# A change to a kernel

A Trainium2 kernel in raw Bass. Each change is traced through the code before it is run; then its result is given, and at the end why.

## The inputs

From the reference program:

~~~python
D_MODEL = 1024
BATCH = 1
SEQ = 256
DEPTH = 1
MEM_LEN = 256
POOL_WINDOWS = (2, 4, 8, 16)
POOL_GROUPS = 4
POOL_GROUP_DIM = D_MODEL // 8
POOL_DIM = POOL_GROUPS * POOL_GROUP_DIM
MLA_HEADS = 8
QK_NOPE_DIM = 128
QK_ROPE_DIM = 64
V_HEAD_DIM = 128
Q_LORA_RANK = 384
KV_LORA_RANK = 256
MLA_V_DIM = MLA_HEADS * V_HEAD_DIM
ROPE_THETA = 10000.0
Q_BLOCK = 128
XATTN_HEADS = 4
XATTN_HEAD_DIM = 128
XATTN_DIM = XATTN_HEADS * XATTN_HEAD_DIM
N_BRANCHES = 3
IN_SPLIT_SIZES = (POOL_DIM, Q_LORA_RANK, KV_LORA_RANK, QK_ROPE_DIM, XATTN_DIM, N_BRANCHES * D_MODEL)
D_IN = sum(IN_SPLIT_SIZES)
N_GROUPS = 4
EXPERTS_PER_GROUP = 8
N_EXPERTS = N_GROUPS * EXPERTS_PER_GROUP
TOP_K = 2
D_EXPERT = D_MODEL // 4
MOE_BLOCK = 128
RMS_EPS = 1e-6
NEG_INF = -1e30
N_HEADS = 16
HEAD_DIM = D_MODEL // N_HEADS
N_MIXERS = 2
CHUNK = 64
LEFT_CHUNKS = 8
BAND = (LEFT_CHUNKS + 1) * CHUNK
REL_CLIP = 128
N_REL = (CHUNK - 1) + REL_CLIP + 1
N_A_LAYERS = (DEPTH + N_MIXERS - 1) // N_MIXERS
def setup_inputs(seed=0):
    out = dict(first_inputs(seed))
    for name, value in second_inputs(seed + 1).items():
        if name != "x":
            out[name + "_2"] = value
    return out
def setup_inputs(seed=0):
    import zlib
    import numpy as np
    out = dict(_drawn_inputs(seed))
    spreads = {}
    factors = {'gate_b': 3.337,
     'mem_norm_g': 2.777,
     'b_router_group': 8.0,
     'b_router_expert': 2.71,
     'g_post_mix_2': 3.501,
     'g_pre_ffn_2': 3.595,
     'g_post_ffn_2': 4.84}
    for name, (base, spread) in spreads.items():
        noise = np.random.default_rng([zlib.crc32(name.encode()), seed]).standard_normal(out[name].shape)
        drawn = base * np.exp(spread * noise) if base else spread * noise
        out[name] = __import__('jax').numpy.asarray(drawn.astype(out[name].dtype))
    for name, factor in factors.items():
        out[name] = (out[name] * factor).astype(out[name].dtype)
    return out
~~~

## The kernel

This version passes the check below. Parts that the changes do not touch are left out, as marked.

~~~python
from contextlib import ExitStack
import numpy as np
import concourse.bass as bass
from concourse import mybir
F = mybir.dt.float32
FR = mybir.dt.float32r
I32 = mybir.dt.int32
ALU = mybir.AluOpType
ACT = mybir.ActivationFunctionType
AX = mybir.AxisListType.X
P = 128
RAW = 8
DENSE = 5
EXT = 10
BIG = 4
PIECES = 4
AHEAD = 3
FILL_X = 2
# ... lines 19 to 25 stand in the diff
EPS = 1e-6
MAGIC = 12582912.0
ABSENT = 3.0e38
TAKEN = 2.0e38
PI_IN = 3.1415925
TWO_PI_1 = 6.28125
TWO_PI_2 = float(np.float32(2 * np.pi - 6.28125))
TWO_PI_3 = float(2 * np.pi - 6.28125 - float(np.float32(2 * np.pi - 6.28125)))
C_ID, C_TRI, C_ONE, C_MASK, C_IOTA, C_RANK, C_INVF, C_END = np.cumsum([0, 128, 128, 1, 256, 32, 4, 32]).tolist()
G_MIX, G_MEM, G_Q, G_KV, G_POOL, G_MIX2, G_FFN2, G_ROUTE, G_FIN, G_EXP, G_END = np.cumsum([0, 8, 8, 3, 2, 4, 8, 8, 8, 8, 8]).tolist()
# ... lines 36 to 60 left out
    def up(self, name, *key):
        if name not in self.sems:
            self.sems[name] = self.semaphore("p_" + name.replace(" ", "_"))
        n = self.count[name] = self.count.get(name, 0) + 1
        assert self.real or (name, key) not in self.value, (name, key)
        self.value[name, key] = n
        self.latest = (self.sems[name], n)
        return self.sems[name], 1
    def at(self, name, *key):
        return (self.sems[name], self.value[name, key]) if self.real else (None, 1)
    def own(self):
        return self.latest
class Counting:
    engine = None
# ... lines 75 to 81 left out
        self.unit, self.first, self.rows, self.k0, self.last = unit, first, rows, k0, last
class Weights:
# ... lines 84 to 86 left out
    def split(self, key, *srcs, k0=0, total=None):
        self.run.setdefault(key, [])
        self.total[key] = total or sum(s.shape[1] for s in srcs)
        for src in srcs:
            k, n = src.shape[1], int(np.prod(src.shape[2:]))
            per = max(1, 1024 // n)
            for a in range(0, k, per):
                rows = min(per, k - a)
                self.run[key].append(len(self.pieces))
                self.pieces.append(Piece(len(self.units), a, rows, k0, k0 + rows == self.total[key]))
                k0 += rows
            self.units.append((src, (k, n), True))
    def whole(self, key, src):
        self.raws[key], self.key[len(self.units)] = len(self.units), key
        self.units.append((src, tuple(src.shape[1:]), False))
    def plan(self):
        freed = [u for u in range(self.dense_end) if self.units[u][2]]
        self.slot, self.before, self.nth = [0] * self.dense_end, [None] * self.dense_end, []
# ... lines 105 to 130 left out
        for z, (src, _, _) in zip(self.slot, self.units):
# ... lines 132 to 134 left out
        for q, p in enumerate(self.pieces):
            self.final[p.unit] = q
def weights(w_in, w_uq, w_uk, w_uv, pool_w, w_mem_kv, w_br_pool, w_br_mla, w_br_mem, w_out, w_gate_e, w_up_e,
            w_down_e, w_qkv, w_o, w_gate, w_up, w_down, cst_pool):
    wt = Weights()
# ... lines 140 to 147 stand in the diff
    wt.split("pool", *rows4(w_in[0], 0, 512))
    uq = w_uq[0].rearrange("(k p) (h c) -> p k h c", p=P, h=8)
    wt.split("uqr", uq[:, :, :, 128:192])
    wt.whole("poolc", cst_pool.rearrange("p (k n) -> p k n", k=8))
    wt.whole("poolw", pool_w[0].rearrange("g c d -> c g d"))
    for a in range(2):
        wt.split(("uqn", a), uq[:, :, 4 * a:4 * a + 4, 0:128])
# ... lines 155 to 171 left out
    wt.dense_end, wt.dense_pieces = len(wt.units), len(wt.pieces)
# ... lines 173 to 176 left out
    wt.expert_end = len(wt.units)
# ... lines 178 to 191 left out
def whole(steps):
    for _ in steps:
        pass
def beside(main, fill, n):
    for _ in main:
        for _ in range(n):
            next(fill, None)
def build(nc, x, mem, positions, w_in, gate_b, w_uq, w_uk, w_uv, pool_w, w_mem_kv, w_br_pool, w_br_mla,
          w_br_mem, w_out, w_gate_e, w_up_e, w_down_e, w_qkv, w_o, w_gate, w_up, w_down,
          gvec, grow, w_route, b_route, rel_ext, cst, cst_pool, out, force_general=False):
# ... lines 202 to 206 left out
def program(nc, ctx, x, mem, positions, gate_b, gvec, grow, w_route, b_route, rel_ext, cst, out, wt,
            w_gate_e, w_up_e, w_down_e, force_general):
    def sb(name, shape, dt=F):
        return ctx.enter_context(nc.sbuf_tensor(name, shape, dt))
    def sem(name):
        return ctx.enter_context(nc.semaphore(name))
    points = Points(sem)
    up, at, own = points.up, points.at, points.own
    bank = [ctx.enter_context(nc.psum_tensor(f"ps{i}", [P, 512], F)) for i in range(8)]
    raw = sb("raw", [P, RAW, 2048])
    with ExitStack() as rounded:
        wh, wl, fra, frb = (rounded.enter_context(nc.sbuf_tensor(n, s, FR)) for n, s in (
            ("wh", [P, PIECES, 1024]), ("wl", [P, PIECES, 1024]), ("fra", [P, 8192]), ("frb", [P, 4096])))
    ext = sb("ext", [P, EXT, 2048])
    hT = [fra[:, a:a + 2048].rearrange("p (t n) -> p t n", t=8) for a in (0, 2048)]
    mT = [fra[:, a:a + 2048].rearrange("p (t n) -> p t n", t=8) for a in (4096, 6144)]
# ... lines 223 to 227 left out
    X = sb("X", [P, 2, 1024])
    H = sb("H", [P, 2, 1024])
    junk = sb("junk", [P, 1024])
    C = sb("C", [P, C_END])
    G = sb("G", [P, G_END])
    st = sb("st", [P, 96])
    big = sb("big", [P, 9984])
    S3 = sb("S3", [P, 3, 512])
    cs = sb("cs", [P, 2, 2, 32])
    posi = sb("posi", [P, 2], I32)
# ... lines 238 to 240 left out
    S = [S3[:, i, :] for i in range(3)]
    scr = S3[:, 0:2, :].rearrange("p a n -> p (a n)")
    PT = [junk[:, 0:512], junk[:, 512:1024]]
    PT4 = [big[:, 8192 + 384 * z:8576 + 384 * z] for z in range(4)]
    ident = C[:, C_ID:C_ID + P]
    half = st[:, 88:90]
    posf = st[:, 92:94]
    cosb, sinb = cs[:, 0, :, :], cs[:, 1, :, :]
    def rms(name):
        k = st[:, RMS[name]:RMS[name] + 8]
        return k[:, 0:4], k[:, 4:8]
# ... lines 252 to 256 left out
    xkT = big[:, 0:1024].rearrange("p (t n) -> p t n", t=4)
    xv = big[:, 1024:2048].rearrange("p (t n) -> p t n", t=2)
    xqT = big[:, 2048:3072].rearrange("p (t n) -> p t n", t=4)
    krT = [big[:, 4352 + 256 * a:4608 + 256 * a] for a in range(2)]
    qrT = big[:, 4864:5888].rearrange("p (t n) -> p t n", t=4)
    qnT = big[:, 5888:7936].rearrange("p (t n) -> p t n", t=8)
    knT = big[:, 7936:9984].rearrange("p (t n) -> p t n", t=8)
    vv = H
    lat = big[:, 5888:6656].rearrange("p (i n) -> p i n", i=2)
# ... lines 266 to 272 stand in the diff
    pT = gb[:, 0, :].rearrange("p (g n) -> p g n", g=4)
    gbt = [gb[:, 0, 0:512], gb[:, 0, 512:1024]]
    gts = [[gb[:, 1, 0:512], gb[:, 1, 512:1024]], [S[0], S[1]]]
    wr = junk[:, 512:800].rearrange("p (k n) -> p k n", k=8)
    brow = rt[:, 16:52]
    x1T = big[:, 512:2560].rearrange("p (t n) -> p t n", t=8)
# ... lines 279 to 298 left out
    tri, ones = C[:, C_TRI:C_TRI + P], C[:, C_ONE:C_ONE + 1].to_broadcast([P, P])
# ... lines 300 to 317 left out
    def piece_view(q):
        p = wt.pieces[q]
        return slot_view(p.unit)[:, p.first:p.first + p.rows, :]
    s_slot = [sem(f"s_slot{z}") for z in range(RAW + EXT + BIG + 1)]
    def landed(u):
        return s_slot[wt.slot[u]], wt.nth[u]
    def released(u):
        if wt.units[u][2]:
# ... lines 326 to 332 stand in the diff
    last = {key: run[-1] for key, run in wt.run.items()}
    LATE = wt.dense_pieces
    branches = [(br, c) for br in (0, 2, 1) for c in range(2)]
    f_go, f_w, f_t, f_h, f_g, f_s, f_a, f_y, f_end, f_done = (
        sem(n) for n in ("f_go", "f_w", "f_t", "f_h", "f_g", "f_s", "f_a", "f_y", "f_end", "f_done"))
    limit = -1 if force_general else CAP
    rr = rms("pre")[1][:, 2:4]
    krow = rt[:, 64:320]
    diag = rt[:, 320:576]
    turned_rows = [S[i].rearrange("p (k n) -> p k n", k=4) for i in range(2)]
# ... lines 343 to 350 stand in the diff
    def pooled(g):
        return at("taken", "poolc") if g == 3 else at("pooled", g)
    def mixed_at(h):
        return at("taken", "poolw") if h == 3 else at("mixed", h)
    def sync(e, real):
        def fetch(u):
            if wt.before[u] is not None:
                e.wait_ge(*released(wt.before[u]))
            src, dst = wt.units[u][0], slot_view(u)
            if len(src.shape) == 4:
                for a in range(src.shape[1]):
                    e.dma_start(dst[:, a, :].rearrange("p (b c) -> p b c", b=src.shape[2]), src[:, a]).then_inc(
                        s_slot[wt.slot[u]], 16)
            else:
                e.dma_start(dst, src).then_inc(s_slot[wt.slot[u]], 16)
        def load(name, dst, src):
            e.dma_start(dst, src).then_inc(s_load[name], 16)
        def gate_bias(n):
# ... lines 369 to 372 left out
                e.wait_ge(*at("biased", n - 2, 1))
            if n == 4:
                e.wait_ge(*at("values", "m", 7))
# ... lines 376 to 389 stand in the diff
            return wt.pieces[wt.run[key][0]].unit
        def expert(n):
            if n == 3:
                e.wait_ge(*at("values", "m", 7))
            if n == 6:
                e.wait_ge(*at("piece", last["br", 2, 1]))
# ... lines 396 to 398 left out
            if n == 10:
                e.wait_ge(*at("piece", last["br", 1, 1]))
            if n == 16:
                e.wait_ge(*at("piece", wt.half_use))
            if n == 18:
                e.wait_ge(*at("piece", last["out", 1]))
# ... lines 405 to 453 left out
    def tensor(e, real):
        tenant = {}
        def enter(b, *freed):
            if tenant.get(b):
                e.wait_ge(*at(*tenant[b]))
            tenant[b] = freed
        def warm(n, b, src=None):
            src = C if src is None else src
            enter(b)
            for _ in range(n):
                e.matmul(bank[b][:, 0:P], src[:, 0:P], src[:, 0:P], start=True, stop=True)
        def turn(name, src, nt, banks, ready, freed="lo", only=None):
            n = 0
            for a in range(0, nt, 4) if only is None else only:
                for i in range(2):
                    k = min(4, nt - a)
                    b = banks[n]
                    n += 1
                    enter(b, freed, name, a, i)
                    for point in ready[i]:
                        e.wait_ge(*point)
# ... lines 475 to 480 stand in the diff
            return t
        def tokens(key, d, y, freed, ready=(), later=()):
            yh, yl = y
            cols = wt.units[wt.pieces[wt.run[key][0]].unit][1][1]
            for q in wt.run[key]:
                p = wt.pieces[q]
                h, l = halves(q)
                for point in ready if p.k0 == 0 else later if p.k0 == 4 else ():
                    e.wait_ge(*point)
                e.wait_ge(*at("wl", q))
                if p.k0 == 0:
                    enter(2 * d, *freed, 0)
                order = [(kk, i) for kk in range(p.rows) for i in range(2)]
                for kk, i in sorted(order, key=lambda s: s[1]) if p.last else order:
                    if (p.k0 + kk, i) == (0, 1):
                        enter(2 * d + 1, *freed, 1)
                    k, sl = p.k0 + kk, slice(P * i, P * i + P)
                    t = two_term(bank[2 * d + i][:, 0:cols], ((yh[:, k, sl], h[:, kk]), (yl[:, k, sl], h[:, kk]),
                                                              (yh[:, k, sl], l[:, kk])), k == 0, k == wt.total[key] - 1)
                    if p.last and (kk, i) == (p.rows - 1, 0):
                        t.then_inc(*up("piece", q, 0))
                t.then_inc(*up("piece", q))
                yield
        def features(key, b0, y, freed, ready=(), later=(), row=None):
            yh, yl = y
            m = wt.units[wt.pieces[wt.run[key][0]].unit][1][1] // P
            for q in wt.run[key]:
                p = wt.pieces[q]
                h, l = halves(q)
                for point in ready if p.k0 == 0 else later if p.k0 == 4 else ():
                    e.wait_ge(*point)
                e.wait_ge(*at("wl", q))
                for kk in range(p.rows):
                    if row:
                        e.wait_ge(*at(*row, p.k0 + kk))
                    for j in range(m):
                        k, sl = p.k0 + kk, slice(P * j, P * j + P)
                        if k == 0 and j % 2 == 0:
                            enter(b0 + j // 2, *freed, j // 2)
                        t = two_term(bank[b0 + j // 2][:, 256 * (j % 2):256 * (j % 2) + 256],
                                     ((h[:, kk, sl], yh[:, k]), (h[:, kk, sl], yl[:, k]), (l[:, kk, sl], yh[:, k])),
                                     k == 0 and j % 2 == 0, k == wt.total[key] - 1, check=False)
                t.then_inc(*up("piece", q))
                yield
        def attention(name, heads, scores, columns, values):
            for step in range(heads + 3):
                if step < heads:
                    scores(step, 4)
                if 0 <= step - 2 < heads:
# ... lines 530 to 532 left out
                    for n, c in enumerate(columns):
                        t = e.transpose(bank[5][:, P * n:P * n + P], S[h % 3][:, c:c + P], ident)
                    t.then_inc(*up("turned", name, h))
                if step >= 3:
                    values(step - 3)
# ... lines 538 to 553 stand in the diff
                             stop=True)
            t.then_inc(*up("scores", "x", h))
        def x_values(h):
            enter(6 + h % 2, "finished", "x", h)
# ... lines 558 to 562 left out
        def latents():
# ... lines 564 to 571 left out
            e.wait_ge(*at("kr turns"))
# ... lines 573 to 625 left out
        def branch(n, y, ready, d=0):
# ... lines 627 to 661 left out
        for _ in range(2):
# ... lines 663 to 666 left out
        for _ in range(2):
            next(out[0])
        turn("merged", merged, 8, (6, 7), [[at("merged", 5, 1)], []], only=(4,))
        for _ in range(2):
# ... lines 671 to 781 left out
        def quarter(c):
            first = dict(ready=[at("lo", "pre", 0, 1)], later=[at("lo", "pre", 4, 1)]) if c == 0 else {}
# ... lines 784 to 827 left out
        def wide(q, acc, freed, y, first, final, ready):
            h, l = halves(q)
            e.wait_ge(*ready)
            e.wait_ge(*at("wl", q))
            for i in range(2):
                for c in range(2):
# ... lines 834 to 837 left out
                    t = two_term(bank[2 * c + i][:, :], ((a, wh_), (b, wh_), (a, wl_)), first, final)
                    if final and (i, c) != (1, 1):
                        t.then_inc(*up("piece", q, i, c))
            t.then_inc(*up("piece", q))
# ... lines 842 to 853 stand in the diff
        fill = other_quarters()
        for step, _ in enumerate(pairs()):
            if step < 12:
                for _ in range(FILL_B[step]):
                    next(fill)
            if step in TILE_AT:
                o_tile(TILE_AT[step])
# ... lines 861 to 873 stand in the diff
                     c == 10 and k == 1, at("al", c))
        for c in range(12):
            if c < 11:
                whole(features(("fg", c), 4 + 2 * (c % 2), hT, ("scaled gate", c), row=("lo", "ffn") if c == 0 else None))
                whole(features(("fu", c), 5 + 2 * (c % 2), hT, ("a", c)))
# ... lines 879 to 909 left out
    def scalar(e, real):
        split, limit_q = [0], [LATE]
        def split_to(n):
            while split[0] <= min(n, limit_q[0] - 1):
                q = split[0]
                p = wt.pieces[q]
                if p.first == 0:
                    e.wait_ge(*landed(p.unit))
                if q == LATE:
                    for u in under_split.values():
                        e.wait_ge(*released(u))
                if q >= PIECES:
                    e.wait_ge(*at("piece", q - PIECES))
                e.copy(halves(q)[0], piece_view(q)).then_inc(*up("wh", q))
                split[0] += 1
        def stream(key):
            for q in wt.run[key]:
                split_to(q + AHEAD)
                yield
        def square(acc, part, scratch, *point, scale=1.0):
            e.activation(scratch[:, 0:part.shape[-1]], part, ACT.Square, scale=scale, accum_out=acc).then_inc(
                *up("squared", *point))
        def keep(dst, b, key, *point):
            e.wait_ge(*key)
            e.copy(dst, b).then_inc(*up("kept", *point))
        def two(b):
            return bank[b][:, :].rearrange("p (j n) -> p j n", j=2)
        def high(name, dst, nt, banks, gcol, only=None):
            n = 0
            for a in range(0, nt, 4) if only is None else only:
                for i in range(2):
                    k = min(4, nt - a)
                    v = bank[banks[n]][:, 0:k * P].rearrange("p (k n) -> p k n", k=k)
                    n += 1
                    o = dst[:, a:a + k, P * i:P * i + P]
                    e.wait_ge(*at("turn", name, a, i))
                    if gcol is None:
                        t = e.copy(o, v)
                    else:
# ... lines 949 to 954 stand in the diff
                    h = step - 2
                    e.wait_ge(*at("turned", name, h))
                    e.copy(to[h % len(to)][:, 0:width], bank[b][:, 0:width]).then_inc(*up("PT", name, h))
# ... lines 958 to 969 left out
        def x_exps(h):
            e.wait_ge(*at("maximum", "x", h))
            for i in range(2):
                t = e.activation(S[h % 3][:, 256 * i:256 * i + 256], bank[4][:, 256 * i:256 * i + 256], ACT.Exp,
                                 bias=mx(h)[:, i:i + 1], scale=float(128 ** -0.5), accum_out=sums(h)[0][:, i:i + 1])
            t.then_inc(*up("exp", "x", h))
        def finish(name, dst):
            def take(h):
# ... lines 978 to 998 stand in the diff
        for j in range(2):
            keep(xqT[:, 2 * j:2 * j + 2, :], two(j), at("piece", last["xq"]), "xq", j)
        def latents():
            yield from stream("qd")
            for i in range(2):
                e.wait_ge(*(at("piece", last["qd"], 0) if i == 0 else at("piece", last["qd"])))
# ... lines 1005 to 1011 left out
            for i in range(2):
                e.wait_ge(*at("piece", last["kvd"]))
                e.wait_ge(*at("squared", "q", 1) if i == 0 else own())
# ... lines 1015 to 1018 left out
            for i in range(2):
                for j in range(2):
                    t = e.activation(ck[0][:, j, P * i:P * i + P], bank[6][:, 256 * i + P * j:256 * i + P * j + P], ACT.Copy,
                                     scale=G[:, G_KV + j:G_KV + j + 1])
# ... lines 1023 to 1079 left out
        for _ in range(2):
# ... lines 1081 to 1084 left out
        for _ in range(2):
            next(out[0])
        high("merged", mo[0], 8, (6, 7), None, only=(4,))
        for _ in range(2):
# ... lines 1089 to 1098 left out
        for i in range(2):
            e.activation(H[:, i, :].rearrange("p (k c) -> p k c", k=8), X[:, i, :].rearrange("p (c k) -> p k c", k=8), ACT.Copy,
                         scale=rms("h2")[1][:, i:i + 1]).then_inc(*up("h2", i))
# ... lines 1102 to 1173 left out
        for step, _ in enumerate(attention("r", 16, 384, causal_exps("r"), r_finish, 6, PT4)):
# ... lines 1175 to 1179 left out
            if step in TILE_AT:
                k = TILE_AT[step]
                split_to(wt.run["o", k // 2][k % 2] + AHEAD)
        q_o = wt.run["o", 3][1]
        for i in range(2):
            for c in range(2):
                e.wait_ge(*(at("piece", q_o) if (i, c) == (1, 1) else at("piece", q_o, i, c)))
# ... lines 1187 to 1196 stand in the diff
            square(rms("ffn")[0][:, i:i + 1], X[:, i, :], junk, "ffn", i, scale=1 / 32)
        for c in range(12):
            z = c % 2
            if c < 11:
# ... lines 1201 to 1203 left out
                e.wait_ge(*at("scaled gate", c, 0))
# ... lines 1205 to 1212 left out
        for i in range(2):
            for c in range(2):
                e.wait_ge(*(at("piece", q_f) if (i, c) == (1, 1) else at("piece", q_f, i, c)))
                e.wait_ge(*(at("squared", "ffn", 1) if (i, c) == (0, 0) else own()))
                square(rms("out")[0][:, 2 * c + i:2 * c + i + 1], bank[2 * c + i][:, :], junk, "out", c, i, scale=1 / 32)
    def general_scalar(e):
        e.wait_ge(f_t, 1)
        for n, (a, i) in enumerate((a, i) for a in (0, 4) for i in range(2)):
            for j in range(4):
                t = e.activation(h2T[:, a + j, P * i:P * i + P], bank[4 + n][:, P * j:P * j + P], ACT.Copy,
                                 scale=G[:, G_EXP + a + j:G_EXP + a + j + 1])
# ... lines 1224 to 1229 left out
    def vector(e, real):
        split, limit_q = [0], [LATE]
        def split_to(n):
            while split[0] <= min(n, limit_q[0] - 1):
                q = split[0]
                h, l = halves(q)
                e.wait_ge(*at("wh", q))
                e.tensor_tensor(l, piece_view(q), h.bitcast(F), ALU.subtract).then_inc(*up("wl", q))
                split[0] += 1
        def stream(key):
# ... lines 1240 to 1252 stand in the diff
                for i in range(2):
                    k = min(4, nt - a)
                    v = bank[banks[n]][:, 0:k * P].rearrange("p (k n) -> p k n", k=k)
                    n += 1
                    h, l = (d[:, a:a + k, P * i:P * i + P] for d in dst)
                    e.wait_ge(*at("hi", name, a, i))
                    if gcol is None:
                        t = e.tensor_tensor(l, v, h.bitcast(F), ALU.subtract)
                    else:
                        for j in range(k):
                            t = e.scalar_tensor_tensor(l[:, j, :], v[:, j, :], G[:, gcol + a + j:gcol + a + j + 1],
                                                       h[:, j, :].bitcast(F), ALU.mult, ALU.subtract)
                    t.then_inc(*up("lo", name, a, i))
# ... lines 1266 to 1283 left out
        def x_soften(h):
# ... lines 1285 to 1288 left out
            e.tensor_scalar(mx(h), mx(h), float(128 ** -0.5), None, ALU.mult).then_inc(*up("maximum", "x", h))
# ... lines 1290 to 1294 left out
        def m_soften(h):
            e.wait_ge(*at("scores", "m", h))
            masked("m", h, bank[4], (C[:, C_MASK + P:C_MASK + 2 * P], C[:, C_MASK:C_MASK + 2 * P]), -float(192 ** -0.5))
        def finish(name, dst):
            def take(h):
                e.wait_ge(*at("out hi", name, h))
# ... lines 1301 to 1343 stand in the diff
            yield
            e.wait_ge(*at("factor", "q", 0))
            for i in range(2):
                e.tensor_scalar(lat[:, i, :], bank[2 + i][:, 0:384], rms("q")[1][:, i:i + 1], None, ALU.mult).then_inc(
# ... lines 1348 to 1352 left out
            e.wait_ge(*at("factor", "kv", 0))
            e.wait_ge(*at("sines"))
            for i in range(2):
                src, tm = bank[i], L3[2][:, 128 * i:128 * i + 128]
                e.tensor_scalar(lat2[:, i, :], src[:, 0:256], rms("kv")[1][:, i:i + 1], None, ALU.mult)
                x1, x2, ct, sn = src[:, 256:288], src[:, 288:320], cosb[:, i, :], sinb[:, i, :]
# ... lines 1359 to 1361 left out
                e.tensor_tensor(tm[:, 96:128], x1, sn, ALU.mult).then_inc(*up("roped k", i))
# ... lines 1363 to 1382 left out
            for i in range(2):
                v = bank[i][:, :].rearrange("p (h c) -> p h c", h=8)
                x1, x2 = v[:, :, 0:32], v[:, :, 32:64]
# ... lines 1386 to 1458 left out
        for _ in range(2):
# ... lines 1460 to 1463 left out
        for _ in range(2):
            next(out[0])
        low("merged", mo, 8, (6, 7), None, only=(4,))
        for _ in range(2):
# ... lines 1468 to 1470 left out
        def first_residual(c, i):
            xs = X[:, i, 512 * c:512 * c + 512]
            e.wait_ge(*(at("piece", last["out", c], 0) if i == 0 else at("piece", last["out", c])))
            e.tensor_tensor(xs, xs, bank[2 * c + i][:, :], ALU.add).then_inc(*up("x1", c, i))
# ... lines 1475 to 1594 left out
        for c in range(2):
            for i in range(2):
                cols = slice(512 * c, 512 * c + 512)
                e.wait_ge(*at("combined", i, c))
                e.tensor_tensor(MO[:, i, cols], X[:, i, cols], bank[4 + 2 * i + c][:, :], ALU.add).then_inc(*up("MO", i, c))
# ... lines 1600 to 1603 left out
        def low_rows(a):
            gain = G[:, G_MIX2 + a:G_MIX2 + a + 4].unsqueeze(2).to_broadcast([P, 4, P])
            for i in range(2):
                e.wait_ge(*at("turn", "pre", a, i))
                if a:
                    e.wait_ge(*at("lo", "pre", 0, i))
# ... lines 1610 to 1613 left out
            split_to(LATE + a // 4)
            for i in range(2):
                l, h = (t[:, a:a + 4, P * i:P * i + P] for t in (hT[1], hT[0]))
                e.wait_ge(*at("hi", "pre", a, i))
# ... lines 1618 to 1631 stand in the diff
                                   krow.unsqueeze(1).to_broadcast([P, 2, 256]), ALU.mult, ALU.mult).then_inc(
                                       *up("kept q", c, 0))
        def keep_k(c):
            e.wait_ge(*at("piece", last["k", c]))
            e.tensor_tensor(kT[:, 2 * c:2 * c + 2, :], bank[1][:, :].rearrange("p (j n) -> p j n", j=2),
                            krow.unsqueeze(1).to_broadcast([P, 2, 256]), ALU.mult).then_inc(*up("kept k", c, 0))
# ... lines 1638 to 1665 left out
        vals = stream(("v", 0))
# ... lines 1667 to 1672 left out
        for step, _ in enumerate(attention("r", 16, r_soften, causal_parts, r_finish)):
# ... lines 1674 to 1681 left out
        def add_normed(name, row, ready):
            e.wait_ge(*ready)
            for i in range(2):
                for c in range(2):
                    e.wait_ge(*at("squared", name, c, i))
                    e.tensor_tensor(H[:, i, 512 * c:512 * c + 512], bank[2 * c + i][:, :],
                                    gb[:, row, 512 * c:512 * c + 512], ALU.mult).then_inc(*up("gained " + name, i, c))
            for i in range(2):
                e.wait_ge(*at("gained " + name, i, 1))
                e.wait_ge(*at("factor", name, i))
                for c in range(2):
                    xs = X[:, i, 512 * c:512 * c + 512]
# ... lines 1694 to 1703 stand in the diff
                e.wait_ge(*at("al", c - 1))
            e.wait_ge(*at("piece", last["fg", c]))
            e.tensor_tensor(S[0].rearrange("p (j n) -> p j n", j=2),
                            bank[4 + 2 * (c % 2)][:, :].rearrange("p (j n) -> p j n", j=2),
                            krow.unsqueeze(1).to_broadcast([P, 2, 256]), ALU.mult).then_inc(*up("scaled gate", c, 0))
        for c in range(12):
            z = c % 2
            if c < 11:
# ... lines 1712 to 1715 left out
                if c == 0:
                    e.wait_ge(*at("factor", "ffn", 1))
# ... lines 1718 to 1720 left out
                e.wait_ge(*at("piece", last["fu", c]))
# ... lines 1722 to 1756 left out
    def gpsimd(e, real):
        def root(name, i, width, n=1, more=False):
            ss, r = rms(name)
            if more:
                e.tensor_tensor(ss[:, i:i + n], ss[:, i:i + n], ss[:, i + 2:i + 2 + n], ALU.add).then_inc(*up("sum", name, i))
                e.wait_ge(*own())
            e.tensor_scalar(ss[:, i:i + n], ss[:, i:i + n], 1.0 / width, EPS, ALU.mult, ALU.add).then_inc(
                *up("mean", name, i))
            e.wait_ge(*own())
            e.tensor_tensor(r[:, i:i + n], ss[:, i:i + n], half[:, 0:n], ALU.pow).then_inc(*up("factor", name, i))
        e.memset(gb[:, 0, 0:P], 0.0).then_inc(*up("zeroed"))
        e.memset(half, -0.5).then_inc(*up("half"))
        e.wait_ge(*have("gvec"))
# ... lines 1770 to 1780 stand in the diff
        e.wait_ge(*at("squared", "h2", 1, 1))
        root("h2", 0, 1024, 2, more=True)
        for i in range(2):
            e.wait_ge(*at("squared", "fin", i))
            root("fin", i, 1024)
        for i in range(2):
            e.wait_ge(*at("squared", "pre", i))
            root("pre", i, 1024)
        e.wait_ge(*own())
        e.tensor_tensor(rr, rms("fin")[1][:, 0:2], rms("pre")[1][:, 0:2], ALU.mult).then_inc(*up("factors"))
        e.wait_ge(*have("bias"))
        e.memset(bias[0:64, :, 192:256], NEG).then_inc(*up("bias masked"))
        def root_of_means(name, i, eps):
            ss, r = rms(name)
            e.wait_ge(*at("squared", name, 1, i))
            e.tensor_scalar(ss[:, i:i + 1], ss[:, i:i + 1], ss[:, i + 2:i + 3], eps, ALU.add, ALU.add).then_inc(
                *up("mean", name, i))
            e.wait_ge(*own())
            e.tensor_tensor(r[:, i:i + 1], ss[:, i:i + 1], half[:, 0:1], ALU.pow).then_inc(*up("factor", name, i))
# ... lines 1800 to 1806 left out
            e.tensor_tensor(r[:, i:i + 1], ss[:, i:i + 1], half[:, 0:1], ALU.pow).then_inc(*up("factor", "ffn", i))
# ... lines 1808 to 1818 left out
    def _(e):
# ... lines 1820 to 1822 left out
    def _(e):
# ... lines 1824 to 1826 left out
    def _(e):
# ... lines 1828 to 1830 left out
    def _(e):
# ... lines 1832 to 1834 left out
    def _(e):
# ... lines 1836 to 1873 left out
~~~

## The check

Each version is built for the chip and then run in the instruction-level simulator with its race detector on. The run must end, and the outputs must be finite and agree with the reference within bounds. A version can fail by a data race, a semaphore race, a deadlock, NaN or inf, wrong values, a read of memory that it has not written, or a refusal by the build. The simulator fills memory that was never written with NaN and refuses most reads of bytes that still belong to an earlier tile.

## Change 1, to the kernel above

~~~diff
--- before.py
+++ after.py
@@ -19,7 +19,9 @@
 FILL_M = 2
 FILL_B = (1, 2, 1, 2) * 3
 TILE_AT = {12: 0, 13: 1, 14: 2, 15: 3, 16: 4, 17: 5, 18: 6}
-WARM = (24, 16, 12, 9, 14, 4)
+WARM = (15, 3, 12, 9, 14, 4)
+MEM_AT = ((4, 0), (5, 0), (6, 0), (7, 0), (2, 0), (3, 0), (4, 1), (5, 1))
+X_AT = ((4, 0), (5, 0), (6, 0), (7, 0), (4, 1), (5, 1), (6, 1), (7, 1))
 FFN_AT = ((0, 0), (1, 0), (2, 0), (3, 0), (6, 0), (7, 0), (0, 1), (1, 1))
 CAP = 32
 NEG = -1.0e30
@@ -140,8 +142,9 @@
     def rows4(w, c0, c1):
         v = w.rearrange("(k p) n -> p k n", p=P)[:, :, c0:c1]
         return [v[:, a:min(a + 4, v.shape[1])] for a in range(0, v.shape[1], 4)]
-    for c in range(2):
-        wt.split(("mkv", c), *rows4(w_mem_kv[0], 512 * c, 512 * c + 512))
+    first, *rest = rows4(w_mem_kv[0], 0, 512)
+    wt.split(("mkv", 0), first[:, 0:2], first[:, 2:4], *rest)
+    wt.split(("mkv", 1), *rows4(w_mem_kv[0], 512, 1024))
     wt.split("xq", *rows4(w_in[0], 1216, 1728))
     wt.split("qd", *rows4(w_in[0], 512, 896))
     wt.split("kvd", *rows4(w_in[0], 896, 1216))
@@ -266,7 +269,7 @@
     kr = big[:, 6656:6912].rearrange("p (i n) -> p i n", i=2)
     lat2 = big[:, 6912:7424].rearrange("p (i n) -> p i n", i=2)
     square_ = big[:, 7424:7936]
-    fr = [big[:, a:a + 64].rearrange("p (i c) -> p i c", i=2) for a in (8000, 8064)]
+    fr = [big[:, a:a + 64].rearrange("p (i c) -> p i c", i=2) for a in (8000, 8064, 8128)]
     L3 = [big[:, 8448 + 512 * z:8960 + 512 * z] for z in range(3)]
     merged = big[:, 0:2048].rearrange("p (i n) -> p i n", i=2)
     uu = big[:, 2048:3072].rearrange("p (i n) -> p i n", i=2)
@@ -326,7 +329,7 @@
             return at("wl", wt.final[u])
         key = wt.key[u]
         return at("taken", key[0], key[1] // 4) if key[0] in ("eg", "eu", "ed") else at("taken", key)
-    s_load = {n: sem("s_" + n) for n in ("mem0", "mem1", "gvec", "cst", "x0", "x1", "pos", "gate0", "gate1",
+    s_load = {n: sem("s_" + n) for n in ("ident", "mem0", "mem1", "gvec", "cst", "x0", "x1", "pos", "gate0", "gate1",
                                          "gfin", "wr", "br", "pm", "pf", "bias", "out")}
     def have(name, n=1):
         return s_load[name], 16 * n
@@ -343,8 +346,8 @@
     under_split = {wt.key[u][0:1] + (wt.key[u][1] // 4,): u
                    for u in range(wt.expert_end) for z in range(4)
                    if wt.slot[u] == RAW + z and RAW + z not in wt.slot[u + 1:wt.expert_end]}
-    def ffn_rows(k):
-        b, half_ = FFN_AT[k]
+    def rows_at(place):
+        b, half_ = place
         return bank[b][:, 256 * half_:256 * half_ + 256]
     def causal_parts(s):
         return s[:, 0:128], s[:, 128:384]
@@ -376,14 +379,18 @@
                 load("wr", wr, w_route.rearrange("p (k n) -> p k n", k=8))
             load(f"gate{n % 2}", gbt[n % 2], gate_b[0, br:br + 1, 512 * c:512 * c + 512].to_broadcast([P, 512]))
         mv, xs, ov = (v.rearrange("a (i p) n -> p (a i) n", p=P) for v in (mem, x, out))
-        for i in range(2):
-            load(f"mem{i}", H[:, i, :], mv[:, i, :])
+        fetch(0)
+        load("ident", C[:, 0:C_TRI], cst[:, 0:C_TRI])
         load("gvec", G[:, :], gvec)
-        load("cst", C[:, :], cst)
-        for u in range(DENSE):
+        load("mem0", H[:, :, 0:512], mv[:, :, 0:512])
+        fetch(1)
+        load("mem1", H[:, :, 512:1024], mv[:, :, 512:1024])
+        fetch(2)
+        for i in range(2):
+            load(f"x{i}", X[:, i, :], xs[:, i, :])
+        for u in range(3, DENSE):
             fetch(u)
-        for i in range(2):
-            load(f"x{i}", X[:, i, :], xs[:, i, :])
+        load("cst", C[:, C_TRI:C_END], cst[:, C_TRI:C_END])
         load("pos", posi[:, :], positions)
         load("br", brow, b_route.to_broadcast([P, 36]))
         def first_unit(*key):
@@ -475,6 +482,20 @@
                     for j in range(k):
                         t = e.transpose(bank[b][:, P * j:P * j + P], src[:, i, P * (a + j):P * (a + j) + P], ident)
                     t.then_inc(*up("turn", name, a, i))
+        def turn_tiles(name, src, table, tiles, ready):
+            for k in tiles:
+                enter(table[k][0], "lo", name, k)
+            for i in range(2):
+                e.wait_ge(*ready[i])
+                for k in tiles:
+                    t = e.transpose(rows_at(table[k])[:, P * i:P * i + P], src[:, i, P * k:P * k + P], ident)
+            t.then_inc(*up("turn", name, tiles[0]))
+        def spread(name, b):
+            enter(b, name, 0)
+            e.wait_ge(*at("diag", name))
+            for i in range(2):
+                t = e.matmul(bank[b][:, P * i:P * i + P], ones, diag[:, P * i:P * i + P], start=True, stop=True)
+            t.then_inc(*up("spread", name))
         def two_term(o, pairs, first, final, check=True):
             for n, (a, w) in enumerate(pairs):
                 t = e.matmul(o, a, w, start=first and n == 0, stop=final and n == 2, skip_group_check=not check)
@@ -538,16 +559,27 @@
                 yield
         e.wait_ge(*at("zeroed"))
         warm(WARM[0], 4, gb[:, 0, :])
+        e.wait_ge(*have("ident"))
+        for tiles in ((0, 1), (2, 3)):
+            turn_tiles("mem", H, MEM_AT, tiles, [have("mem0")] * 2)
+        warm(WARM[1], 0)
+        keys_ = features(("mkv", 0), 0, mT, ("kept xk",), row=("lo", "mem"))
+        next(keys_)
+        turn_tiles("mem", H, MEM_AT, (4, 5, 6, 7), [have("mem1")] * 2)
+        whole(keys_)
+        vals = tokens(("mkv", 1), 1, mT, ("kept", "xv"))
+        next(vals)
         e.wait_ge(*have("cst"))
-        turn("mem", H, 8, (4, 5, 6, 7), [[at("scaled", "mem", i)] for i in range(2)])
-        warm(WARM[1], 0)
-        whole(features(("mkv", 0), 0, mT, ("kept", "xk"), [at("lo", "mem", 0, 1)], [at("lo", "mem", 4, 1)]))
-        whole(tokens(("mkv", 1), 1, mT, ("kept", "xv")))
-        turn("x", H, 8, (4, 5, 6, 7), [[at("scaled", "x", i)] for i in range(2)])
-        whole(features("xq", 0, hT, ("kept", "xq"), [at("lo", "x", 0, 1)], [at("lo", "x", 4, 1)]))
+        spread("mem row", 4)
+        next(vals)
+        turn_tiles("x", H, X_AT, range(4), [at("scaled", "x", i) for i in range(2)])
+        whole(vals)
+        turn_tiles("x", H, X_AT, range(4, 8), [at("scaled", "x", i) for i in range(2)])
+        whole(features("xq", 0, hT, ("kept", "xq"), row=("lo", "x")))
         def x_scores(h, b):
             enter(b, "exp", "x", h)
             if h == 0:
+                e.wait_ge(*at("kept xk", 1))
                 e.wait_ge(*at("kept", "xq", 1))
             for i in range(2):
                 t = e.matmul(bank[b][:, 256 * i:256 * i + 256], xqT[:, h, P * i:P * i + P], xkT[:, h, :], start=True,
@@ -842,12 +874,6 @@
         def o_tile(k):
             wide(wt.run["o", k // 2][k % 2], 0, "gained o", (mT[0][:, k, :], mT[1][:, k, :]), k == 0, k == 7,
                  at("finished", "r", k))
-        def spread(name, b):
-            enter(b, name, 0)
-            e.wait_ge(*at("diag", name))
-            for i in range(2):
-                t = e.matmul(bank[b][:, P * i:P * i + P], ones, diag[:, P * i:P * i + P], start=True, stop=True)
-            t.then_inc(*up("spread", name))
         for n, _ in enumerate(quarter(0)):
             if n == 4:
                 spread("krow", 6)
@@ -861,13 +887,7 @@
         o_tile(7)
         warm(WARM[3], 4)
         for tiles in ((0, 1, 2, 3), (4, 5), (6, 7)):
-            for k in tiles:
-                enter(FFN_AT[k][0], "lo", "ffn", k)
-            for i in range(2):
-                e.wait_ge(*at("added", "o", i, tiles[0] // 4))
-                for k in tiles:
-                    t = e.transpose(ffn_rows(k)[:, P * i:P * i + P], X[:, i, P * k:P * k + P], ident)
-            t.then_inc(*up("turn", "ffn", tiles[0]))
+            turn_tiles("ffn", X, FFN_AT, tiles, [at("added", "o", i, tiles[0] // 4) for i in range(2)])
         def ffn_down(c):
             for k in range(2):
                 wide(wt.run["fd", c][k], 0, "gained out", (ah[c % 2][:, k, :], al[c % 2][:, k, :]), c == 0 and k == 0,
@@ -949,6 +969,11 @@
                         for j in range(k):
                             t = e.activation(o[:, j, :], v[:, j, :], ACT.Copy, scale=G[:, gcol + a + j:gcol + a + j + 1])
                     t.then_inc(*up("hi", name, a, i))
+        def high_tiles(name, dst, table, tiles, group, gcol):
+            for k in tiles:
+                e.wait_ge(*at("turn", name, group))
+                e.activation(dst[:, k, :], rows_at(table[k]), ACT.Copy, scale=G[:, gcol + k:gcol + k + 1]).then_inc(
+                    *up("hi", name, k))
         def attention(name, heads, width, exps, finish, b=5, to=PT):
             for step in range(heads + 3):
                 if 0 <= step - 2 < heads:
@@ -978,21 +1003,31 @@
                 e.wait_ge(*at("values", name, h))
                 e.copy(dst[:, h, :], bank[6 + h % 2][:, 0:256]).then_inc(*up("out hi", name, h))
             return take
-        e.wait_ge(*have("mem0"))
-        square(rms("mem")[0][:, 0:1], H[:, 0, :], junk, "mem", 0)
+        split_to(0)
         e.wait_ge(*have("gvec"))
-        high("mem", mT[0], 8, (4, 5, 6, 7), G_MEM)
-        split_to(0)
+        for tiles in ((0, 1), (2, 3), (4, 5), (6, 7)):
+            high_tiles("mem", mT[0], MEM_AT, tiles, min(tiles[0], 4), G_MEM)
+            split_to(1 + tiles[0] // 2)
+        for i in range(2):
+            e.wait_ge(*have(f"x{i}"))
+            if i:
+                e.wait_ge(*own())
+            square(rms("x")[0][:, i:i + 1], X[:, i, :], junk, "x", i)
+        for i in range(2):
+            e.wait_ge(*own())
+            square(rms("mem")[0][:, i:i + 1], H[:, i, :], junk, "mem", i)
         whole(stream(("mkv", 0)))
-        e.wait_ge(*have("x0"))
-        e.wait_ge(*at("squared", "mem", 0))
-        square(rms("x")[0][:, 0:1], X[:, 0, :], junk, "x", 0)
-        for j in range(2):
-            keep(xkT[:, 2 * j:2 * j + 2, :], two(j), at("piece", last["mkv", 0]), "xk", j)
-        whole(stream(("mkv", 1)))
-        high("x", hT[0], 8, (4, 5, 6, 7), G_MIX)
-        for i in range(2):
-            keep(xv[:, i, :], bank[2 + i][:, :], at("piece", last["mkv", 1]), "xv", i)
+        vals = stream(("mkv", 1))
+        for _ in range(2):
+            next(vals)
+        high_tiles("x", hT[0], X_AT, range(4), 0, G_MIX)
+        whole(vals)
+        high_tiles("x", hT[0], X_AT, range(4, 8), 4, G_MIX)
+        e.wait_ge(*at("factor", "mem", 0))
+        for i in range(2):
+            e.wait_ge(*at("piece", last["mkv", 1]))
+            e.activation(xv[:, i, :], bank[2 + i][:, :], ACT.Copy, scale=rms("mem")[1][:, i:i + 1]).then_inc(
+                *up("kept", "xv", i))
         e.wait_ge(*at("angles"))
         e.activation(cs[:, :, :, :], cs[:, :, :, :], ACT.Sin).then_inc(*up("sines"))
         whole(stream("xq"))
@@ -1187,10 +1222,8 @@
                 if (i, c) != (0, 0):
                     e.wait_ge(*own())
                 square(rms("o")[0][:, 2 * c + i:2 * c + i + 1], bank[2 * c + i][:, :], junk, "o", c, i, scale=1 / 32)
-        for k in range(8):
-            e.wait_ge(*at("turn", "ffn", (0, 4, 6)[(k >= 4) + (k >= 6)]))
-            e.activation(hT[0][:, k, :], ffn_rows(k), ACT.Copy, scale=G[:, G_FFN2 + k:G_FFN2 + k + 1]).then_inc(
-                *up("hi", "ffn", k))
+        for tiles in ((0, 1, 2, 3), (4, 5), (6, 7)):
+            high_tiles("ffn", hT[0], FFN_AT, tiles, tiles[0], G_FFN2)
         split_to(q_o + AHEAD)
         for i in range(2):
             e.wait_ge(*(at("squared", "o", 1, 1) if i == 0 else own()))
@@ -1240,13 +1273,19 @@
             for q in wt.run[key]:
                 split_to(q + AHEAD)
                 yield
-        def square(acc, part, *point):
-            e.tensor_tensor_reduce(scr[:, 0:part.shape[-1]], part, part, 1.0, 0.0, ALU.mult, ALU.add, acc).then_inc(
-                *up("squared dve", *point))
-        def scaled(name, dst, src, i):
-            e.wait_ge(*at("factor", name, i))
-            e.tensor_scalar(dst[:, i, :], src[:, i, :], rms(name)[1][:, i:i + 1], None, ALU.mult).then_inc(
-                *up("scaled", name, i))
+        def low_tiles(name, dst, table, tiles, gcol):
+            for k in tiles:
+                e.wait_ge(*at("hi", name, k))
+                e.scalar_tensor_tensor(dst[1][:, k, :], rows_at(table[k]), G[:, gcol + k:gcol + k + 1],
+                                       dst[0][:, k, :].bitcast(F), ALU.mult, ALU.subtract).then_inc(*up("lo", name, k))
+        def spread(name, factors):
+            for i in range(2):
+                t = e.tensor_scalar(diag[:, P * i:P * i + P], ident, factors[:, i:i + 1], None, ALU.mult)
+            t.then_inc(*up("diag", name))
+        def spread_row(name, b):
+            e.wait_ge(*at("spread", name))
+            e.tensor_copy(krow, bank[b][:, 0:256]).then_inc(*up(name, 0))
+            e.wait_ge(*own())
         def low(name, dst, nt, banks, gcol, only=None):
             n = 0
             for a in range(0, nt, 4) if only is None else only:
@@ -1301,43 +1340,32 @@
                 e.tensor_tensor(dst[1][:, h, :], bank[6 + h % 2][:, 0:256],
                                 dst[0][:, h, :].bitcast(F), ALU.subtract).then_inc(*up("finished", name, h))
             return take
-        e.wait_ge(*have("mem1"))
-        square(rms("mem")[0][:, 1:2], H[:, 1, :], "mem")
-        for i in range(2):
-            scaled("mem", H, H, i)
-        low("mem", mT, 8, (4, 5, 6, 7), G_MEM)
         split_to(0)
+        for tiles in ((0, 1), (2, 3), (4, 5), (6, 7)):
+            low_tiles("mem", mT, MEM_AT, tiles, G_MEM)
+            split_to(1 + tiles[0] // 2)
+        e.wait_ge(*at("factor", "x", 0))
+        e.wait_ge(*at("turn", "mem", 4))
+        e.wait_ge(*at("squared", "mem", 1))
+        for i in range(2):
+            e.tensor_scalar(H[:, i, :], X[:, i, :], rms("x")[1][:, i:i + 1], None, ALU.mult).then_inc(*up("scaled", "x", i))
+        split_to(5)
+        e.wait_ge(*at("factor", "mem", 0))
+        e.wait_ge(*have("ident"))
+        spread("mem row", rms("mem")[1])
         whole(stream(("mkv", 0)))
-        e.wait_ge(*have("x1"))
-        e.wait_ge(*at("squared dve", "mem"))
-        square(rms("x")[0][:, 1:2], X[:, 1, :], "x")
-        e.wait_ge(*at("turn", "mem", 4, 1))
-        for i in range(2):
-            scaled("x", H, X, i)
-        e.wait_ge(*have("pos"))
+        spread_row("mem row", 4)
+        for j in range(2):
+            e.wait_ge(*at("piece", last["mkv", 0]))
+            e.tensor_tensor(xkT[:, 2 * j:2 * j + 2, :], bank[j][:, :].rearrange("p (j n) -> p j n", j=2),
+                            krow.unsqueeze(1).to_broadcast([P, 2, 256]), ALU.mult).then_inc(*up("kept xk", j))
+        vals = stream(("mkv", 1))
+        for _ in range(2):
+            next(vals)
+        low_tiles("x", hT, X_AT, range(4), G_MIX)
+        whole(vals)
+        low_tiles("x", hT, X_AT, range(4, 8), G_MIX)
         e.wait_ge(*have("cst"))
-        e.tensor_copy(posf, posi[:, :]).then_inc(*up("angle", "positions"))
-        e.wait_ge(*own())
-        for i in range(2):
-            t = e.tensor_scalar(fr[0][:, i, :], C[:, C_INVF:C_INVF + 32], posf[:, i:i + 1], None, ALU.mult)
-        t.then_inc(*up("angle", "raw"))
-        for f, shift in ((0, 0.25), (1, 0.0)):
-            o = cs[:, f, :, :]
-            e.wait_ge(*own())
-            e.tensor_scalar(fr[1], fr[0], float(1 / (2 * np.pi)), shift, ALU.mult, ALU.add).then_inc(*up("angle", f, "turns"))
-            for c in (MAGIC, -MAGIC):
-                e.wait_ge(*own())
-                e.tensor_scalar(fr[1], fr[1], c, None, ALU.add).then_inc(*up("angle", f, c))
-            for n, c in enumerate((TWO_PI_1, TWO_PI_2, TWO_PI_3)):
-                e.wait_ge(*own())
-                e.scalar_tensor_tensor(o, fr[1], -c, fr[0] if n == 0 else o, ALU.mult, ALU.add).then_inc(*up("angle", f, n))
-            if f == 0:
-                e.wait_ge(*own())
-                e.tensor_scalar(o, o, float(np.pi / 2), None, ALU.add).then_inc(*up("angle", f, "cosine"))
-            e.wait_ge(*own())
-            e.tensor_scalar(o, o, PI_IN, -PI_IN, ALU.min, ALU.max).then_inc(*(up("angles") if f else up("angle", f, "in")))
-        whole(stream(("mkv", 1)))
-        low("x", hT, 8, (4, 5, 6, 7), G_MIX)
         whole(stream("xq"))
         def latents():
             yield from stream("qd")
@@ -1618,14 +1646,6 @@
                 e.tensor_tensor(l, turned_rows[i], h.bitcast(F), ALU.subtract).then_inc(*up("lo", "pre", a, i))
         low_rows(0)
         low_rows(4)
-        def spread(name, factors):
-            for i in range(2):
-                t = e.tensor_scalar(diag[:, P * i:P * i + P], ident, factors[:, i:i + 1], None, ALU.mult)
-            t.then_inc(*up("diag", name))
-        def spread_row(name, b):
-            e.wait_ge(*at("spread", name))
-            e.tensor_copy(krow, bank[b][:, 0:256]).then_inc(*up(name, 0))
-            e.wait_ge(*own())
         def keep_q(c):
             e.wait_ge(*at("piece", last["q", c]))
             e.scalar_tensor_tensor(qT[:, 2 * c:2 * c + 2, :], bank[0][:, :].rearrange("p (j n) -> p j n", j=2), 0.125,
@@ -1694,10 +1714,7 @@
                     e.scalar_tensor_tensor(xs, H[:, i, 512 * c:512 * c + 512], rms(name)[1][:, i:i + 1], xs, ALU.mult,
                                            ALU.add).then_inc(*up("added", name, i, c))
         add_normed("o", 0, have("pm"))
-        for k in range(8):
-            e.wait_ge(*at("hi", "ffn", k))
-            e.scalar_tensor_tensor(hT[1][:, k, :], ffn_rows(k), G[:, G_FFN2 + k:G_FFN2 + k + 1], hT[0][:, k, :].bitcast(F),
-                                   ALU.mult, ALU.subtract).then_inc(*up("lo", "ffn", k))
+        low_tiles("ffn", hT, FFN_AT, range(8), G_FFN2)
         split_to(wt.run["o", 3][1] + AHEAD)
         def scaled_gate(c):
             if c:
@@ -1770,11 +1787,33 @@
         e.tensor_tensor(G[:, G_MIX2:G_MIX2 + 8], G[:, G_MIX2:G_MIX2 + 8], G[:, G_FIN:G_FIN + 8], ALU.mult).then_inc(
             *up("gains"))
         e.wait_ge(*own())
-        for name in ("mem", "x"):
-            e.wait_ge(*at("squared", name, 0))
-            root(name, 0, 1024)
-            e.wait_ge(*at("squared dve", name))
-            root(name, 1, 1024)
+        for name in ("x", "mem"):
+            e.wait_ge(*at("squared", name, 1))
+            root(name, 0, 1024, 2)
+        e.wait_ge(*have("pos"))
+        e.wait_ge(*have("cst"))
+        e.tensor_copy(posf, posi[:, :]).then_inc(*up("angle", "positions"))
+        e.wait_ge(*own())
+        for i in range(2):
+            t = e.tensor_scalar(fr[0][:, i, :], C[:, C_INVF:C_INVF + 32], posf[:, i:i + 1], None, ALU.mult)
+        t.then_inc(*up("angle", "raw"))
+        for f, shift in ((0, 0.25), (1, 0.0)):
+            o = cs[:, f, :, :]
+            e.wait_ge(*own())
+            e.tensor_scalar(fr[1], fr[0], float(1 / (2 * np.pi)), shift, ALU.mult, ALU.add).then_inc(*up("angle", f, "turns"))
+            for c in (MAGIC, -MAGIC):
+                e.wait_ge(*own())
+                e.tensor_scalar(fr[1], fr[1], c, None, ALU.add).then_inc(*up("angle", f, c))
+            for n, c in enumerate((TWO_PI_1, TWO_PI_2, TWO_PI_3)):
+                e.wait_ge(*own())
+                e.tensor_scalar(fr[2], fr[1], -c, None, ALU.mult).then_inc(*up("angle", f, n, "part"))
+                e.wait_ge(*own())
+                e.tensor_tensor(o, fr[2], fr[0] if n == 0 else o, ALU.add).then_inc(*up("angle", f, n))
+            if f == 0:
+                e.wait_ge(*own())
+                e.tensor_scalar(o, o, float(np.pi / 2), None, ALU.add).then_inc(*up("angle", f, "cosine"))
+            e.wait_ge(*own())
+            e.tensor_scalar(o, o, PI_IN, -PI_IN, ALU.min, ALU.max).then_inc(*(up("angles") if f else up("angle", f, "in")))
         for name, width in (("q", 384), ("kv", 256)):
             e.wait_ge(*at("squared", name, 1))
             root(name, 0, width, 2)
~~~

### Trace

1. Hunks in order.
- `WARM` shortened; `MEM_AT`, `X_AT` map eight tiles to (bank, half).
- Weights: ("mkv", 0) becomes three units of 2, 2 and 4 rows.
- `fr` gains big[:, 8128:8192]; an "ident" load semaphore is added; `ffn_rows` becomes `rows_at`.
- Sync: identity loaded apart from the rest of C; mem loaded by column halves; loads reordered.
- Tensor: `turn_tiles`, `spread` moved up; mem transposed raw; "mem row" spread in bank 4; x_scores waits "kept xk".
- Scalar: `high_tiles`; all four squares; xv scaled on leaving PSUM.
- Vector: `low_tiles`, `spread`, `spread_row` moved; xk scaled by krow; angles removed.
- GpSimd: roots of x and mem with n=2, then the angles.

2. Weights. `per = max(1, 1024 // 512)` = 2, so the units of 2, 2, 4 rows give pieces 0 | 1 | 2, 3, with k0 = 0, 2, 4, 6; the total is 2+2+4 = 8, so `last` falls on piece 3. ("mkv", 1) keeps pieces 4..7 and xq starts at 8. Piece numbers are unchanged; units shift by one. Units 0..4 are fetched once each. `p.first == 0` holds for piece 1, so unit 1's landing is waited. The slot plan and later fetch order are partly left out and are computed from the units list.

3. Loads. C[:, 0:128] under "ident" and C[:, 128:] under "cst" cover C without overlap. Does any reader use the wrong name? The warms that read C and the transposes follow `have("ident")`; `ones` in spread follows `have("cst")` on tensor; the vector diag waits "ident"; vector waits "cst" before later masks; GpSimd waits "cst" before C_INVF. Tiles 0..3 read H columns 0:512 (mem0), tiles 4..7 columns 512:1024 (mem1). Names match bytes.

4. Banks on tensor. warm leaves bank 4 with an empty tenant. Tiles 0..3 enter 4, 5, 6, 7. Piece 0 enters 0 and 1 with ("kept xk", 0) and ("kept xk", 1). Tiles 4..7 enter 2, 3, then 4 and 5, waiting lo mem 0 and 1. Could tile 6 enter bank 4 while tile 0 is being read? Scalar's read precedes, since vector waits "hi", and PE waits "lo". tokens enters 2 and 3 after lo mem 4 and 5. spread enters 4 after lo mem 6. x tiles 0..3 wait "mem row" 0, lo mem 7, 2, 3; x tiles 4..7 wait lo x 0..3. xq enters 0 and 1 after "kept xk". Scalar and vector on one bank: tiles 0..3 and x 0..3 lie in different banks, and halves 1 are filled only after halves 0 are drained. No bank is shared at one time.

5. Open accumulations: banks 0, 1 stay open while transposes go to 2..5; banks 2, 3 stay open while spread and x go to 4..7. The Trainium skill's PSUM page says a first matmul clears bits for its own bank only, so the partial sums survive. The two spread matmuls use disjoint columns and accumulate nothing.

6. Deadlock by hand. Scalar's split bounds are 1, 2, 3, 4 with tiles 0, 2, 4, 6; only q=4 waits a piece, piece 0, which needs lo mem 0, 1 and wl 0. Vector has those before asking for wh 4. Tensor pieces 1..3 need lo 2..7 and wl 1..3, all within that loop. Next scalar does four squares, needing x0 and x1, whose loads follow no waiting fetch. GpSimd roots follow. Vector's H rewrite waits factor x, then split_to(5) needs wh 5, which scalar's stream gives after piece 1. Tensor's piece 4 needs wl 4, already done; spread then needs diag, after factor mem. Vector's stream to 6 needs piece 2. Tensor piece 5 needs wl 5.

7. Middle and last trips: two `next(vals)` give splits 7 and 8; q=8 waits piece 4, done before spread. x 0..3 are transposed before tensor's piece 6; scalar and vector treat them before asking for 9 and 10, where q=10 waits piece 6, which needs only wl 6. Piece 7 needs wl 7, done. xq's early pieces have wl 8..10. Scalar then waits "angles", which GpSimd reaches after the mem root with only loads to await. No cycle shows.

8. H and junk. Vector overwrites H with scaled x: are mem's readers finished? It waits turn mem 4 (tensor count later than tiles 0..3) and squared mem 1, preceded by an own wait on squared mem 0. Scalar's squares lack a mem wait, yet scalar has passed turn mem 4, which followed both mem loads on tensor. Each junk rewrite follows `own()`. Writes are ordered.

9. krow and diag: `spread` writes both diag halves, PE waits "diag", vector waits "spread", copies bank 4 to krow and waits own before use. rt[:, 64:576] is disjoint from brow at 16:52; rt's allocation is left out. Matmul ones.T @ diag gives r[n] on every partition, the token factor for xkT's free axis. xv uses r per partition, with tokens as partitions, after factor mem 0. Gain is applied per feature in high and low tiles. Since scaling by a token factor commutes with the matmul, values agree. x_scores waits "kept xk" 1, and xv's count precedes xq's on "kept".

10. GpSimd angles. Operands are all SBUF; scalar_tensor_tensor has been split into tensor_scalar and tensor_tensor through fr[2]. Is each same-engine read waited? Every step has `own()`, including fr[2] to o and o to the next fr[2]. Keys ("angle", f, n, "part") are distinct. Turn counts are small integers, so the product with 6.28125 is exact and the split adds only tiny rounding. `half[:, 0:n]` with n=2 fits two columns.

11. fr[2] at 8128..8191: square_ ends at 7936, L3 starts at 8448. knT covers it later; the factors for q and kv come on GpSimd after the angles, so latents follow. Semaphores: "angle" and "angles" now belong to GpSimd alone, "squared" gains only scalar increments here, "kept xk" is vector's. A clash of increments does not show.

12. FFN: groups 0, 4, 6 are the former (0, 4, 6) choice; waits and operands are the same. Removed keys such as ("turn", "x", 4, 1) have no printed reader left.

13. Forecast: no printed access is left unordered. The riskiest is the rewrite of H by scaled x, closed by `e.wait_ge(*at("squared", "mem", 1))` with the turn wait above it. Residual doubt lies in left-out slot planning and in the GpSimd pointer scalar. A pass is expected.

Verdict before the run: it passes the check (chance of passing: 77 in 100).

### Result

The version passed the check. It also gave the right result on a Trainium2 chip.

## Why change 1 passed

A near version failed with a data race:

~~~text
PsumBankConflict: PSUM bank conflict (core 0): DVE READ(ps2) and the earlier Activation READ(ps2) both use PSUM bank 2, partitions 0-31, and nothing orders them: the earlier instruction is Activation instruction #11 and engine DVE is only synchronized with Activation instructions through #8.
Prior Instruction I-5776 : ACT Activation wait:S[p_turn]>=3 out=[dt.float32r@fra_set+5632:[[8192, 128], [1, 256]]] in=[dt.float32@ps2_set+256:[[512, 128], [1, 256]], 0, dt.float32@G_set+14:[[65, 128], [1, 1]], 0] func=ActivationFunctionType.Copy  update:S[p_hi]++1
[cut]
~~~

From that version to this one:

~~~diff
--- before.py
+++ after.py
@@ -21,5 +21,5 @@
 TILE_AT = {12: 0, 13: 1, 14: 2, 15: 3, 16: 4, 17: 5, 18: 6}
 WARM = (15, 3, 12, 9, 14, 4)
-MEM_AT = ((4, 0), (5, 0), (6, 0), (7, 0), (2, 0), (3, 0), (2, 1), (3, 1))
+MEM_AT = ((4, 0), (5, 0), (6, 0), (7, 0), (2, 0), (3, 0), (4, 1), (5, 1))
 X_AT = ((4, 0), (5, 0), (6, 0), (7, 0), (4, 1), (5, 1), (6, 1), (7, 1))
 FFN_AT = ((0, 0), (1, 0), (2, 0), (3, 0), (6, 0), (7, 0), (0, 1), (1, 1))
@@ -484,6 +484,6 @@
                     t.then_inc(*up("turn", name, a, i))
         def turn_tiles(name, src, table, tiles, ready):
-            for b, k in {table[k][0]: k for k in tiles}.items():
-                enter(b, "lo", name, k)
+            for k in tiles:
+                enter(table[k][0], "lo", name, k)
             for i in range(2):
                 e.wait_ge(*ready[i])
@@ -573,6 +573,7 @@
         spread("mem row", 4)
         next(vals)
-        turn_tiles("x", H, X_AT, range(8), [at("scaled", "x", i) for i in range(2)])
+        turn_tiles("x", H, X_AT, range(4), [at("scaled", "x", i) for i in range(2)])
         whole(vals)
+        turn_tiles("x", H, X_AT, range(4, 8), [at("scaled", "x", i) for i in range(2)])
         whole(features("xq", 0, hT, ("kept", "xq"), row=("lo", "x")))
         def x_scores(h, b):
@@ -1020,6 +1021,7 @@
         for _ in range(2):
             next(vals)
-        high_tiles("x", hT[0], X_AT, range(8), 0, G_MIX)
+        high_tiles("x", hT[0], X_AT, range(4), 0, G_MIX)
         whole(vals)
+        high_tiles("x", hT[0], X_AT, range(4, 8), 4, G_MIX)
         e.wait_ge(*at("factor", "mem", 0))
         for i in range(2):
@@ -1361,6 +1363,7 @@
         for _ in range(2):
             next(vals)
-        low_tiles("x", hT, X_AT, range(8), G_MIX)
+        low_tiles("x", hT, X_AT, range(4), G_MIX)
         whole(vals)
+        low_tiles("x", hT, X_AT, range(4, 8), G_MIX)
         e.wait_ge(*have("cst"))
         whole(stream("xq"))
~~~

The place likeliest to break is a PSUM bank that holds two tiles, read by ScalarE and VectorE. `low_tiles` waits only for its own tile's `hi`, so it does not hold off ScalarE's reading of another tile in that bank.

In the near version mem tiles 4 and 6 were both in bank 2, tiles 5 and 7 both in bank 3, and all four in one turn group. The message's ScalarE read is tile 6: output 4096 + 6·256 = 5632, gain column 8 + 6 = 14, `p_turn` at 3, the third group. The VectorE read is likely tile 4; the message does not name it.

The passing `MEM_AT` puts tiles 6 and 7 at `(4, 1), (5, 1)`. Within the group each bank then holds one tile, and `enter` first waits for `lo` of tiles 0 and 1, by when both engines have read the earlier halves.

x had the same shape: tiles k and k + 4 share a bank in `X_AT`. The split into `range(4)` and `range(4, 8)` puts that `lo` wait between them; a run with only x unsplit was not run.

The rule comes from the message and from the Trainium skill's PSUM page: two engines on one bank and quadrant collide, reads against reads included.

The trace in hindsight. The forecast was right. Step 4 decided it: tiles 6 and 7 enter banks 4 and 5 after `lo` of tiles 0 and 1, x tiles 4..7 wait `lo` of x 0..3, and "halves 1 are filled only after halves 0 are drained". That is exactly the order whose lack broke the near version. Step 13 ranked the rewrite of H as riskiest, while the near run points to the banks. Step 10's small turn counts rest on positions that are not printed; steps 2 and 9 rest on left-out slot planning and rt's allocation. The pass settles these, and step 13's doubts over slot planning and the GpSimd pointer scalar, for the tested inputs; the chip run agreed.

To carry over. When two tiles are packed into halves of one PSUM bank and two engines each read every tile, check that the second half is filled only after the slower reader has finished the first half, or that the second reader waits until the first has read both halves. A per-tile wait between the two readers does not order them across tiles.
